# A change to a kernel

A Trainium2 kernel in Tile. Each change is traced through the code before it is run; then its result is given, and at the end why.

## The inputs

From the reference program:

~~~python
D_MODEL = 1024
BATCH = 1
SEQ = 256
DEPTH = 2
GRID_W = 64
CTX_LEN = 256
HEAD_DIM = D_MODEL // 16
FNET_GROUPS = 4
FNET_GROUP_DIM = D_MODEL // 8
FNET_WIDTH = FNET_GROUPS * FNET_GROUP_DIM
RET_HEADS = 4
RET_QK_DIM = HEAD_DIM
RET_V_DIM = 2 * HEAD_DIM
RET_CHUNK = 128
EVEN_SPLITS = (FNET_WIDTH,
               FNET_WIDTH + RET_HEADS * RET_QK_DIM,
               FNET_WIDTH + 2 * RET_HEADS * RET_QK_DIM,
               FNET_WIDTH + 2 * RET_HEADS * RET_QK_DIM + RET_HEADS * RET_V_DIM)
EVEN_IN_WIDTH = FNET_WIDTH + 2 * RET_HEADS * RET_QK_DIM + 2 * RET_HEADS * RET_V_DIM
EVEN_OUT_WIDTH = FNET_WIDTH + RET_HEADS * RET_V_DIM
DIFF_HEADS = 8
DIFF_V_DIM = 2 * HEAD_DIM
ODD_IN_WIDTH = 3 * DIFF_HEADS * 2 * HEAD_DIM
ODD_OUT_WIDTH = DIFF_HEADS * DIFF_V_DIM
Q_BLOCK = 128
ROPE_BASE = 10000.0
FFN_DIM = 256 * ((8 * D_MODEL // 3 + 255) // 256)
N_EXPERTS = 8
TOP_K = 2
EXPERT_DIM = 7 * D_MODEL // 2
N_MOD = 6
EPS = 1e-6
~~~

The reference program's inputs, by name, type and shape:

~~~text
x: float32 [1, 256, 1024]
c: float32 [1, 1024]
ctx: float32 [1, 256, 1024]
c_ctx: float32 [1024]
w_mod: float32 [2, 1024, 6144]
b_mod: float32 [2, 6144]
w_in_even: float32 [1, 1024, 2048]
w_out_even: float32 [1, 1024, 1024]
ret_decay_fwd: float32 [1, 4]
ret_decay_bwd: float32 [1, 4]
ffn_w1: float32 [1, 1024, 2816]
ffn_w3: float32 [1, 1024, 2816]
ffn_w2: float32 [1, 2816, 1024]
w_in_odd: float32 [1, 1024, 3072]
w_out_odd: float32 [1, 1024, 1024]
q_norm_gain: float32 [1, 64]
k_norm_gain: float32 [1, 64]
lambda_q1: float32 [1, 64]
lambda_k1: float32 [1, 64]
lambda_q2: float32 [1, 64]
lambda_k2: float32 [1, 64]
subln_gain: float32 [1, 128]
w_router: float32 [1, 1024, 8]
moe_w1: float32 [1, 8, 1024, 3584]
moe_w3: float32 [1, 8, 1024, 3584]
moe_w2: float32 [1, 8, 3584, 1024]
~~~

## The kernel

This version passes the check below. Parts that the changes do not touch are left out, as marked.

~~~python
import math
from collections import deque
from contextlib import ExitStack
import numpy as np
import concourse.bacc as bacc
import concourse.bass as bass
import concourse.tile as tile
from concourse import mybir
from concourse.bass_utils import run_bass_kernel_spmd
F32 = mybir.dt.float32
F32R = mybir.dt.float32r
U32 = mybir.dt.uint32
I32 = mybir.dt.int32
AF = mybir.ActivationFunctionType
ALU = mybir.AluOpType
AX = mybir.AxisListType
P = 128
D = 1024
KT = D // P
NC = 256
T = 512
FFN = 2816
NFT = FFN // P
EXP = 8
EDIM = 3584
NF = EDIM // 512
EPS = 1e-6
RAW, RAW0, RAWF, RAW2, RAW3, WS, WS2 = 4, 5, 6, 5, 2, 3, 1
LAM_INIT = 0.8 - 0.6 * float(np.exp(-0.3))
S_DEC, S_QG, S_QGS, S_KG, S_KGS, S_SUB, S_LAM, S_BMOD, S_C, S_WR = np.cumsum(
    [0, 8, 64, 64, 64, 64, 1, 4, 96, 16])
S_END = int(S_WR) + 64
C_ID, C_RC, C_RS, C_R, C_IO, C_TRI, C_END = np.cumsum([0, 128, 128, 128, 128, 128, 128])
def program(ctx, tc, a, out, upto=99, tap=None):
    nc = tc.nc
    V, S, G, TE = nc.vector, nc.scalar, nc.gpsimd, nc.tensor
    if tap is None:
        def tap(*_):
            pass
    def pool(name, bufs=1, **kw):
        return tc.tile_pool(name=name, bufs=bufs, **kw)
# ... lines 42 to 47 left out
    xs = [early.enter_context(pool("xc", side="right")).tile([P, KT, NC], F32, name="xc"),
          keep.tile([P, KT, NC], F32, name="xl")]
    def bank(name="ps"):
        return ps.tile([P, 512], F32, tag="ps", name=name)
    def t512(name):
        return tmp.tile([P, 512], F32, tag="t", name=name, bufs=6)
    def split(hi, lo, full, eng=None):
        S.copy(hi, full)
        (eng or V).tensor_tensor(lo, full, hi.bitcast(F32), op=ALU.subtract)
    def mm3(o, wh, wl, xh, xl, first, last, **kw):
        TE.matmul(o, wh, xh, start=first, stop=False, **kw)
        TE.matmul(o, wh, xl, start=False, stop=False, **kw)
        TE.matmul(o, wl, xh, start=False, stop=last, **kw)
    small = keep.tile([P, S_END], F32, name="small")
    nc.sync.dma_start(small, a["small"])
    const = keep.tile([P, C_END], F32, name="const")
# ... lines 64 to 66 left out
    ident = const[:, C_ID:C_ID + P]
    ones = keep.tile([P, P], F32, name="ones")
    V.memset(ones, 1.0)
    ring, pairs = [], [wsp] * WS
    def buffers(*pools):
        ring[:] = [p for p, n in pools for _ in range(n)]
    def load(src):
        p = ring.pop(0)
        ring.append(p)
        t = p.tile([P, 2048], F32, tag="raw", name="raw")
        nc.sync.dma_start(t, src)
        return t
    class Stream:
        def __init__(self, ahead):
            self.todo, self.ready, self.split_, self.ahead, self.eng = deque(), deque(), deque(), ahead, V
        def add(self, *srcs):
            self.todo.extend(srcs)
        def _more(self):
            t = load(self.todo.popleft())
            self.ready.extend((t, q) for q in range(2))
        def fetch(self, n=None):
            for _ in range(n or not self.ready):
                self._more()
        def prepare(self, n):
            while len(self.split_) < n and (self.ready or self.todo):
                self.fetch()
                t, q = self.ready.popleft()
                p = pairs.pop(0)
                pairs.append(p)
                hi = p.tile([P, 1024], F32R, tag="whi", name="whi")
                lo = p.tile([P, 1024], F32R, tag="wlo", name="wlo")
                split(hi, lo, t[:, 1024 * q:1024 * (q + 1)], self.eng)
                self.split_.append((hi, lo))
        def take(self, ahead=None):
            self.prepare(1 + (self.ahead if ahead is None else ahead))
            return self.split_.popleft()
    W = Stream(1)
    seq = [(e, f) for e in range(EXP) for f in range(NF)]
    def plan_experts():
        for i, at in enumerate(seq + [None]):
            srcs = [a[n][at] for n in ("moe_w1", "moe_w3") if at]
            if i:
                srcs.append(a["moe_w2"][seq[i - 1]])
            W.add(*(b[:, 2048 * h:2048 * (h + 1)] for b in srcs for h in range(2)))
    silu_c = keep.tile([P, KT, 32], F32, name="silu_c")
    V.memset(silu_c, 0.0)
    S.activation(silu_c[:, :, 0:2], small[:, S_C:S_C + 16].rearrange("p (k s) -> p k s", s=2), AF.Silu)
    mods = [keep.tile([P, 48, 2], F32, name=f"mods{l}") for l in range(2)]
    def adaln(l, chunks):
        last = None
        def done(c, row):
            pt = bank("pt")
            for b in range(4):
                TE.transpose(pt[:, P * b:P * (b + 1)], row[:, P * b:P * (b + 1)], ident)
            red = tmp.tile([P, 4, 2], F32, tag="red", name="red", bufs=2)
            V.tensor_reduce(red, pt.rearrange("p (b j s) -> p b s j", b=4, j=4)[:, :, 0:2, :],
                            axis=AX.X, op=ALU.add)
            m = mods[l][:, 4 * c:4 * c + 4, :]
            bm = small[:, S_BMOD + 48 * l + 4 * c:S_BMOD + 48 * l + 4 * c + 4]
            V.tensor_tensor(m, red, bm.unsqueeze(2).to_broadcast([P, 4, 2]), op=ALU.add)
            if c // 2 in (1, 4):
                V.tensor_scalar_add(m, m, 1.0)
        for c in chunks:
            pm = bank("pm")
            for half in range(2):
                w = load(a["w_mod"][l, c, half]).rearrange("p (k n) -> p k n", n=512)
                for j in range(4):
                    TE.matmul(pm[32 * j:32 * j + 32, :], silu_c[:, 4 * half + j, :], w[:, j, :],
                              start=half == 0, stop=half == 1)
                if half == 0:
                    if last:
                        done(*last)
                    yield
            row = t512("row")
            S.copy(row, pm)
            last = c, row
            yield
        done(*last)
        yield
    def run(steps, n=None):
        while n is None or n > 0:
            try:
                next(steps)
            except StopIteration:
                return
            if n is not None:
                n -= 1
    def mod(l, m, kt, s):
        return mods[l][:, 8 * m + kt, s:s + 1]
    def new_acc():
        return tmp.tile([P, T], F32, tag="acc", name="acc", bufs=1)
    def add_square(acc, kt, s, eng=V):
        c = slice(NC * s, NC * (s + 1))
        if kt == 0:
            S.activation(acc[:, c], xs[s][:, kt], AF.Square)
        else:
            sq = t512("sq")[:, :NC]
            S.activation(sq, xs[s][:, kt], AF.Square)
            eng.tensor_tensor(acc[:, c], acc[:, c], sq, op=ALU.add)
    def rsqrt(r, w, scale):
        h = tmp.tile([P, 8], F32, tag="rh", name="rh", bufs=2)[:, :w]
        g = tmp.tile([P, 8], F32, tag="rg", name="rg", bufs=2)[:, :w]
        V.tensor_scalar(h, r, scale, EPS, op0=ALU.mult, op1=ALU.add)
# ... lines 170 to 172 left out
        for _ in range(3):
# ... lines 174 to 179 left out
    class Rstd:
        def __init__(self, src, n, cols):
            self.m, self.n = cols // P, n
            self.pt = bank("pt")
            for i in range(self.m):
                TE.transpose(self.pt[:, P * i:P * (i + 1)], src[:, P * i:P * (i + 1)], ident)
        def root(self):
            m = self.m
            r = tmp.tile([P, 4], F32, tag="r4", name="r4", bufs=2)[:, :m]
            V.tensor_reduce(r, self.pt[:, :P * m].rearrange("p (m q) -> p m q", q=P), axis=AX.X, op=ALU.add)
            yield
            yield from rsqrt(r, m, 1.0 / self.n)
            self.r = r
        def chain(self):
            yield from self.root()
            m, r = self.m, self.r
            self.dg = t512("dg").rearrange("p (m q) -> p m q", q=P)[:, :m]
            V.tensor_tensor(self.dg, ident.unsqueeze(1).to_broadcast([P, m, P]),
                            r.unsqueeze(2).to_broadcast([P, m, P]), op=ALU.mult)
            yield
        def get(self):
            pr = bank("pr")[:, :P * self.m]
            TE.matmul(pr, ones, self.dg.rearrange("p m q -> p (m q)"), start=True, stop=True)
            return pr
    def rstd_of(src, n, cols):
        r = Rstd(src, n, cols)
        run(r.chain())
        yield
        yield r.get()
    def modulated(l, m, rstd, kts, kinds, hhi, hlo):
        for kt in kts:
            t = t512("nt")
            cs = [slice(NC * i, NC * (i + 1)) for i in range(len(kinds))]
            for c, s in zip(cs, kinds):
                V.scalar_tensor_tensor(t[:, c], xs[s][:, kt], mod(l, m + 1, kt, s), rstd[:, c],
                                       op0=ALU.mult, op1=ALU.mult)
                yield
            for c, s in zip(cs, kinds):
                shift = mod(l, m, kt, s)
                if kt % 2:
                    S.activation(t[:, c], t[:, c], AF.Identity, bias=shift)
                    S.copy(hhi[:, kt, c], t[:, c])
                    G.tensor_tensor(hlo[:, kt, c], t[:, c], hhi[:, kt, c].bitcast(F32), op=ALU.subtract)
                else:
                    S.activation(hhi[:, kt, c], t[:, c], AF.Identity, bias=shift)
                    V.scalar_tensor_tensor(hlo[:, kt, c], t[:, c], shift, hhi[:, kt, c].bitcast(F32),
                                           op0=ALU.add, op1=ALU.subtract)
                yield
    def together(a, b):
        for _ in a:
            next(b, None)
        run(b)
    def normed_by(acc, n, cols, filler, n1, n2):
        run(filler, n1)
        steps = rstd_of(acc, n, cols)
        next(steps)
        run(filler, n2)
        return next(steps)
    def half_norms(l, m, acc):
        steps = rstd_of(acc[:, :NC], D, NC)
        next(steps)
        hhi, hlo = yield
        rstd = next(steps)
        lat = Rstd(acc[:, NC:], D, NC)
        together(modulated(l, m, rstd, range(KT), (0,), hhi[:, :, :NC], hlo[:, :, :NC]), lat.chain())
        yield
        run(modulated(l, m, lat.get(), range(KT), (1,), hhi[:, :, NC:], hlo[:, :, NC:]))
        yield
    def residual(l, m, dt, po, acc, kinds=(0, 1), eng=V):
        for i, s in enumerate(kinds):
            V.scalar_tensor_tensor(xs[s][:, dt], po[:, NC * i:NC * (i + 1)], mod(l, m, dt, s), xs[s][:, dt],
                                   op0=ALU.mult, op1=ALU.add)
            if acc is not None:
                add_square(acc, dt, s, eng)
    def token_major(hhi, hlo, banks):
        banks.extend(bank("ptm") for _ in range(4))
        for q in range(4):
            wh, wl = W.take()
            for k2 in range(2):
# ... lines 259 to 265 left out
                yield
    def transposed(po, w, hh, hl, off=0):
        wh, wl = w
        for kt in range(KT):
            c = slice(off + P * kt, off + P * (kt + 1))
            mm3(po, wh[:, c], wl[:, c], hh(kt), hl(kt), kt == 0, kt == KT - 1)
# ... lines 272 to 274 left out
    raw0_st = ExitStack()
    raw0 = raw0_st.enter_context(pool("raw0", RAW0, reuse_waits="tile"))
    buffers((raw0, RAW0), (rawp, RAW))
    acc = new_acc()
    for s in range(2):
        for kt in range(KT):
            add_square(acc, kt, s)
    first = adaln(0, (0, 2))
# ... lines 283 to 286 left out
    rstd = next(steps)
# ... lines 288 to 291 left out
    hhi = act.tile([P, KT, T], F32R, tag="hhi", name="hhi")
    hlo = act.tile([P, KT, T], F32R, tag="hlo", name="hlo")
# ... lines 294 to 306 left out
    with ExitStack() as st:
        mix = st.enter_context(pool("mix"))
        qz = {n: mix.tile([P, 4, T], F32R, name=f"qz{n}") for n in "hl"}
        for n in "hl":
            G.memset(qz[n].bitcast(F32), 0.0)
        kT = {n: mix.tile([P, 2, T], F32R, name=f"kT{n}") for n in "hl"}
        yf = mix.tile([P, 4, T], F32, name="yf")
        fch = mix.tile([P, 1280], F32R, tag="ath", name="fch")
        fcl = mix.tile([P, 1280], F32R, tag="atl", name="fcl")
        uh = mix.tile([P, 4, 512], F32R, tag="tok", name="uh", bufs=2)
        ul = mix.tile([P, 4, 512], F32R, tag="tok", name="ul", bufs=2)
        fc = load(a["four"])
        split(fch, fcl, fc[:, :1280])
        for tt, po in enumerate(fb):
# ... lines 321 to 323 left out
        def four_a(gr):
            ah = mix.tile([P, 2, T], F32R, tag="fah", name="fah")
            al = mix.tile([P, 2, T], F32R, tag="fal", name="fal")
            for s in range(2):
                pa = bank("pa")
                for t2 in range(2):
                    d = slice(P * gr, P * (gr + 1))
                    n = slice(512 * t2, 512 * (t2 + 1))
                    mm3(pa, uh[:, 2 * s + t2, d], ul[:, 2 * s + t2, d], fch[:, n], fcl[:, n], t2 == 0, t2 == 1)
                pv = pa.rearrange("p (c n) -> p c n", c=2)
                split(ah[:, :, NC * s:NC * (s + 1)], al[:, :, NC * s:NC * (s + 1)], pv)
            return ah, al
        def four_b(gr, ah, al):
            py = bank("py")
            for c in range(2):
                m = slice(1024 + P * c, 1024 + P * (c + 1))
                mm3(py, fch[:, m], fcl[:, m], ah[:, c], al[:, c], c == 0, c == 1)
            S.copy(yf[:, gr], py)
# ... lines 342 to 353 left out
        lg = mix.tile([P, 8], F32, name="lg")
        u = mix.tile([P, 8], F32, name="u")
        v2 = mix.tile([P, 8], F32, name="v2")
        w2 = mix.tile([P, 8], F32, name="w2")
        V.tensor_scalar_mul(u, dec, -1.0)
        V.tensor_tensor(u, u, dec, op=ALU.min)
# ... lines 360 to 371 left out
        masks = mix.tile([P, 4, 6, P], F32, name="masks")
        R = const[:, C_R:C_R + P]
        dist = mix.tile([P, 8, P], F32, tag="ath", name="dist")
# ... lines 375 to 380 left out
        for h in range(4):
            lf, lb = lg[:, h:h + 1], lg[:, 4 + h:5 + h]
            ex = mix.tile([P, 7, P], F32, tag="fah", name="ex")
# ... lines 384 to 399 left out
        tok = mix.tile([P, 4, 512], F32, tag="tok", name="qk", bufs=2)
        for tt, po in enumerate(qb):
# ... lines 402 to 439 left out
        vh = mix.tile([P, 4, 512], F32R, tag="tok", name="vh", bufs=2)
        vl = mix.tile([P, 4, 512], F32R, tag="tok", name="vl", bufs=2)
        for tt, po in enumerate(vb):
# ... lines 443 to 445 left out
        oms = [mix.tile([P, 2, T], F32, tag=f"fa{n}", name=f"om{n}") for n in "hl"]
# ... lines 447 to 450 left out
        def scores(h):
            ah = mix.tile([P, 1536], F32R, tag="ath", name="ah")
            al = mix.tile([P, 1536], F32R, tag="atl", name="al")
# ... lines 454 to 470 left out
        def gate(h):
            pg = bank("pg")
            transposed(pg, W.take(), lambda k: hhi[:, k], lambda k: hlo[:, k])
            sg = t512("sg")
            S.activation(sg, pg, AF.Silu)
            return sg
# ... lines 477 to 500 left out
        mh = act.tile([P, KT, T], F32R, tag="hhi", name="mh")
        ml = act.tile([P, KT, T], F32R, tag="hlo", name="ml")
        for kt in range(4):
# ... lines 504 to 508 left out
        for kt in range(4, KT):
# ... lines 510 to 512 left out
        if upto <= 3:
            return
    sf = ctx.enter_context(ExitStack())
    rawf = sf.enter_context(pool("rawf", RAWF, reuse_waits="tile"))
    buffers((rawf, RAWF), (rawp, RAW))
    for g in range(2):
        W.add(a["ffn_13"][g])
    for g in range(NFT // 2):
        if 2 * g + 2 < NFT:
            W.add(a["ffn_13"][2 * g + 2])
        W.add(a["ffn_2"][g])
        if 2 * g + 3 < NFT:
            W.add(a["ffn_13"][2 * g + 3])
    acc = new_acc()
    for dt in range(KT - 2):
        po = bank("po")
        transposed(po, W.take(), lambda k: mh[:, k], lambda k: ml[:, k])
        residual(0, 2, dt, po, acc)
    ws = [W.take() for _ in range(2)]
    for s in range(2):
        tk = slice(NC * s, NC * (s + 1))
        for i, w in enumerate(ws):
            po = bank("po")[:, :NC]
            transposed(po, w, lambda k: mh[:, k, tk], lambda k: ml[:, k, tk])
            residual(0, 2, KT - 2 + i, po, acc, (s,))
            if s == 1 and i == 0:
                norms = half_norms(0, 3, acc)
                run(norms, 1)
    tap("x0a0", xs[0])
    tap("x0a1", xs[1])
    if upto <= 4:
        return
    ad1 = adaln(1, range(0, 12))
    hhi = act.tile([P, KT, T], F32R, tag="hhi", name="hhi")
    hlo = act.tile([P, KT, T], F32R, tag="hlo", name="hlo")
    run(ad0)
    norms.send((hhi, hlo))
    acc = new_acc()
    fp = sf.enter_context(pool("ffn", 3))
    gg = []
    def ffn_hidden(ft):
        if ft >= NFT:
            return
        if ft % 2 == 0:
            gg.append(tuple(fp.tile([P, 2, T], F32R, tag=f"g{n}", name=f"g{n}") for n in "hl"))
        gh, gl = gg[-1]
        p1, p3 = bank("p1"), bank("p3")
        if ft == 0:
            ws = [W.take() for _ in range(2)]
            for s in range(2):
                tk = slice(NC * s, NC * (s + 1))
                for kt in range(KT):
                    for po, (wh, wl) in zip((p1, p3), ws):
                        c = slice(P * kt, P * (kt + 1))
                        mm3(po[:, tk], wh[:, c], wl[:, c], hhi[:, kt, tk], hlo[:, kt, tk], kt == 0, kt == KT - 1)
                run(norms, 1)
        else:
            for po in (p1, p3):
                transposed(po, W.take(), lambda k: hhi[:, k], lambda k: hlo[:, k])
        sl = t512("sl")
        S.activation(sl, p1, AF.Silu)
        V.tensor_mul(sl, sl, p3)
        split(gh[:, ft % 2], gl[:, ft % 2], sl)
    ffn_hidden(0)
    ffn_hidden(1)
    NG = NFT // 2
    for g in range(NG):
        ffn_hidden(2 * g + 2)
        gh, gl = gg[g]
        if g == NG - 3:
            buffers((rawp, RAW))
        if g == NG - 1:
            ws = [W.take() for _ in range(2)]
            for s in range(2):
                tk = slice(NC * s, NC * (s + 1))
                for dt in range(KT):
                    po = bank("po")[:, :NC]
                    wh, wl = ws[dt // 4]
                    for k in range(2):
                        c = slice(256 * (dt % 4) + P * k, 256 * (dt % 4) + P * (k + 1))
                        mm3(po, wh[:, c], wl[:, c], gh[:, k, tk], gl[:, k, tk], k == 0, k == 1)
                    residual(0, 5, dt, po, acc, (s,))
                    if s == 1 and dt == 3:
                        norms = half_norms(1, 0, acc)
                        run(norms, 1)
            break
        for dt in range(KT):
            if dt % 4 == 0:
                wh, wl = W.take()
            po = bank("po")
            for k in range(2):
                c = slice(256 * (dt % 4) + P * k, 256 * (dt % 4) + P * (k + 1))
                mm3(po, wh[:, c], wl[:, c], gh[:, k], gl[:, k], k == 0, k == 1)
            residual(0, 5, dt, po, None)
        if g > 0:
            run(ad1, 1)
        ffn_hidden(2 * g + 3)
    tap("x0b0", xs[0])
    tap("x0b1", xs[1])
    if upto <= 5:
        return
    sf.close()
    for g in range(4):
        W.add(*(a["w_in_odd"][i, g] for i in ((0, 1, 2) if g else (1, 0, 2))))
    W.add(*(a["w_out_odd"][g] for g in range(4)))
    hhi = act.tile([P, KT, T], F32R, tag="hhi", name="hhi")
    hlo = act.tile([P, KT, T], F32R, tag="hlo", name="hlo")
    run(ad1, 3)
    norms.send((hhi, hlo))
    with ExitStack() as st:
        at = st.enter_context(pool("att"))
        lp = at.tile([P, 2], F32, name="lp")
        for i in range(2):
# ... lines 626 to 629 left out
        le = at.tile([P, 2], F32, name="le")
        S.activation(le, pl[:, 0:2], AF.Exp)
        lam = at.tile([P, 1], F32, name="lam")
# ... lines 633 to 635 left out
        sub = at.tile([P, 1], F32, name="sub")
        V.tensor_scalar_mul(sub, small[:, S_SUB:S_SUB + 1], 1.0 - LAM_INIT)
        tabs = {}
        for nm, o in (("q", S_QG), ("k", S_KG)):
            t = at.tile([P, 2, 2, 64], F32, name=f"tab_{nm}")
            for i, (cc, g0) in enumerate(((C_RC, o), (C_RS, o + 64))):
                V.tensor_tensor(t[:, i], const[:, cc:cc + P].rearrange("p (t d) -> p t d", t=2),
                                small[:, g0:g0 + 64].unsqueeze(1).to_broadcast([P, 2, 64]), op=ALU.mult)
            tabs[nm] = t
        qzs = [{n: at.tile([P, 2, 2, NC], F32R, name=f"qz{n}{i}") for n in "hl"} for i in range(2)]
        for q in qzs:
            for n in "hl":
                G.memset(q[n].bitcast(F32), 0.0)
        oh = at.tile([P, KT, NC], F32R, name="oh")
        ol = at.tile([P, KT, NC], F32R, name="ol")
        def proj_halves(done):
            ws = [W.take() for _ in range(2)]
            for half in range(2):
                pb = bank("pp")
                for kt in range(KT):
                    wh, wl = ws[kt // 4]
                    c = slice(256 * (kt % 4), 256 * (kt % 4 + 1))
                    for i in range(2):
                        po = pb[:, 256 * i:256 * (i + 1)]
                        tk = slice(NC * half + P * i, NC * half + P * (i + 1))
                        kw = dict(skip_group_check=True)
                        TE.matmul(po, hhi[:, kt, tk], wh[:, c], start=kt == 0 and i == 0, stop=False, **kw)
                        TE.matmul(po, hhi[:, kt, tk], wl[:, c], start=False, stop=False, **kw)
                        TE.matmul(po, hlo[:, kt, tk], wh[:, c], start=False, stop=kt == KT - 1 and i == 1, **kw)
                if half == 0:
                    first = pb
                    yield
            done(0, first)
            done(1, pb)
            yield
        def proj(tiles, done):
            banks = [bank("pp") for _ in range(len(tiles) // 2)]
            for q in range(2):
                wh, wl = W.take()
                for k4 in range(4):
                    kt = 4 * q + k4
# ... lines 677 to 689 left out
        def normed(nm, half, po):
            sq = t512("sq")
            S.activation(sq, po, AF.Square)
            ss = tmp.tile([P, 8], F32, tag="ss", name="ss", bufs=2)
# ... lines 694 to 715 left out
        def heads(r):
            pt = bank("pt")
            for h in range(2):
                for i in range(2):
                    TE.transpose(pt[:, P * (2 * h + i):P * (2 * h + i + 1)],
                                 r[:, 256 * i + P * h:256 * i + P * (h + 1)], ident)
            return pt.rearrange("p (h t) -> p h t", h=2)
        class Group:
            def __init__(self, g):
                self.kT = {n: at.tile([P, 2, T], F32R, tag=f"kT{n}", name=f"kT{n}", bufs=2) for n in "hl"}
                self.v = {n: at.tile([P, 4, 256], F32R, tag=f"v{n}", name=f"v{n}", bufs=2) for n in "hl"}
                self.qz = qzs[g % 2]
                self.r = {}
                self.q = proj(range(2, 4), lambda half, po: self.norm("q", half, po))
                norm_k = lambda half, po: self.norm("k", half, po)
                self.k = proj(range(4), norm_k) if g else proj_halves(norm_k)
                self.vs = proj(range(4), self.values)
            def norm(self, nm, half, po):
                self.r[nm, half] = normed(nm, half, po)
            def values(self, half, po):
                pv = po.rearrange("p (t c) -> p t c", t=2)
                split(self.v["h"][:, 2 * half:2 * half + 2], self.v["l"][:, 2 * half:2 * half + 2], pv)
            def keys(self, half):
                pt = heads(self.r["k", half])
                tk = slice(NC * half, NC * (half + 1))
                split(self.kT["h"][:, :, tk], self.kT["l"][:, :, tk], pt)
            def queries(self):
                pt = heads(self.r["q", 1])
                for m in range(2):
                    rows = slice(64 * m, 64 * m + 64)
                    hi = self.qz["h"][rows, :, m]
                    S.mul(hi, pt[rows], 0.125)
                    V.scalar_tensor_tensor(self.qz["l"][rows, :, m], pt[rows], 0.125, hi.bitcast(F32),
                                           op0=ALU.mult, op1=ALU.subtract)
        class Attend:
            def __init__(self, g, grp):
                self.g, self.grp, self.probs = g, grp, {}
                self.aT = [None, None]
                self.po = None
            def scores(self, h, qt):
                es, rs_ = [], []
                qz, kT = self.grp.qz, self.grp.kT
                for m in range(2):
# ... lines 759 to 761 left out
                    mx = tmp.tile([P, 1], F32, tag="mx", name="mx", bufs=4)
                    V.tensor_reduce(mx, pS, axis=AX.X, op=ALU.max, negate=True)
                    ex = t512("ex")
                    sm = tmp.tile([P, 1], F32, tag="sm", name="sm", bufs=4)
# ... lines 766 to 773 left out
            def turn(self, h, qt):
                if qt == 0:
                    self.aT[h] = {n: at.tile([P, 4, NC], F32R, tag=f"aT{n}", name=f"aT{n}", bufs=2) for n in "hl"}
                pt = bank("pt")
                for kt in range(4):
                    TE.transpose(pt[:, P * kt:P * (kt + 1)], self.probs[h, qt][:, P * kt:P * (kt + 1)], ident)
                qs = slice(P * qt, P * (qt + 1))
                split(self.aT[h]["h"][:, :, qs], self.aT[h]["l"][:, :, qs], pt.rearrange("p (k q) -> p k q", k=4))
            def mix(self, h):
                if h == 0:
                    self.po = bank("po")
                e = slice(P * h, P * (h + 1))
                v, aT = self.grp.v, self.aT[h]
                for kt in range(4):
                    mm3(self.po[:, NC * h:NC * (h + 1)], v["h"][:, kt, e], v["l"][:, kt, e],
                        aT["h"][:, kt], aT["l"][:, kt], kt == 0, kt == 3)
            def finish(self, hs=(0, 1)):
                c = slice(NC * hs[0], NC * (hs[-1] + 1))
                n = NC * len(hs)
                sq = t512("sq")[:, :n]
                S.activation(sq, self.po[:, c], AF.Square)
                t = t512("ot")[:, :n]
                S.mul(t, self.po[:, c], sub)
                yield
                steps = rstd_of(sq, P, n)
                next(steps)
                yield
                V.tensor_mul(t, t, next(steps))
                c = slice(2 * self.g + hs[0], 2 * self.g + hs[-1] + 1)
                tv = t.rearrange("p (h t) -> p h t", t=NC)
                split(oh[:, c], ol[:, c], tv)
                yield
        def out_proj(g):
            for q in range(2):
                wh, wl = W.take()
                for b in range(2):
                    po = bank("po")
                    for i in range(2):
                        dt = 4 * q + 2 * b + i
                        for j in range(2):
                            c = slice(512 * j + P * (dt % 4), 512 * j + P * (dt % 4 + 1))
                            mm3(po[:, NC * i:NC * (i + 1)], wh[:, c], wl[:, c],
                                oh[:, 2 * g + j], ol[:, 2 * g + j], j == 0, j == 1)
                    for i in range(2):
                        residual(1, 2, 4 * q + 2 * b + i, po[:, NC * i:NC * (i + 1)], None, (1,))
                yield
        grp = Group(0)
        W.eng = G
        run(grp.k, 1)
        run(norms)
        run(grp.k)
        run(grp.q)
        run(grp.vs, 1)
        grp.queries()
        run(grp.vs, 1)
        grp.keys(0)
        run(grp.vs, 2)
        grp.keys(1)
        run(grp.vs)
        fin = iter(())
        for g in range(4):
# ... lines 835 to 868 left out
        early.close()
        raw2 = ctx.enter_context(pool("raw2", RAW2, side="right", reuse_waits="tile"))
        W.fetch(len(W.todo))
        buffers((raw2, RAW2), (rawp, RAW))
# ... lines 873 to 882 left out
        cst = keep.tile([P, EXP], F32, name="cst")
# ... lines 884 to 910 left out
        W.eng = V
        ws = [W.take(0) for _ in range(2)]
        pos = [bank("po") for _ in range(4)]
        xT = {}
        def part(j, dt):
            wh, wl = ws[dt // 4]
            c = slice(512 * j + P * (dt % 4), 512 * j + P * (dt % 4 + 1))
            po = pos[dt // 2][:, NC * (dt % 2):NC * (dt % 2 + 1)]
            f, e = j == 0 and dt % 2 == 0, j == 1 and dt % 2 == 1
            kw = dict(skip_group_check=True)
            TE.matmul(po, wh[:, c], oh[:, 6 + j], start=f, stop=False, **kw)
            TE.matmul(po, wh[:, c], ol[:, 6 + j], start=False, stop=False, **kw)
            TE.matmul(po, wl[:, c], oh[:, 6 + j], start=False, stop=e, **kw)
        def sums(dt):
            if dt % 4 == 0:
                for tt in range(2):
                    xT[tt, dt // 4] = bank("xT")
            for tt in range(2):
                x_ = xs[1][:, dt, P * tt:P * (tt + 1)]
                TE.matmul(pl[:, 8 * tt:8 * (tt + 1)], x_, wr[:, dt], start=dt == tt == 0, stop=dt == KT - 1 and tt == 1,
                          skip_group_check=True)
                TE.transpose(xT[tt, dt // 4][:, P * (dt % 4):P * (dt % 4 + 1)], x_, ident)
# ... lines 933 to 937 left out
        acc = new_acc()
# ... lines 939 to 950 left out
        for tt in range(2):
# ... lines 952 to 962 left out
    W.ahead = WS + WS2 - 1
    mo = ctx.enter_context(pool("moe"))
    rstd = mo.tile([P, 2], F32, name="rstd")
    V.tensor_copy(rstd, pss[:, 0:2])
    run(rsqrt(rstd, 2, 1.0 / D))
    lg2 = mo.tile([P, 2, EXP], F32, name="lg2")
    for tt in range(2):
# ... lines 970 to 972 left out
    io = const[:, C_IO:C_IO + P]
    m8 = mo.tile([P, 2, 8], F32, name="m8")
    ix = mo.tile([P, 2, 8], U32, name="ix")
    fx = mo.tile([P, 2, 8], F32, name="fx")
    for tt in range(2):
# ... lines 978 to 980 left out
    ohs = [mo.tile([P, 2, EXP], F32, name=f"oh{i}") for i in range(2)]
    sel = mo.tile([P, 2, EXP], F32, name="sel")
# ... lines 983 to 985 left out
    V.tensor_add(sel, ohs[0], ohs[1])
    run(ad1)
    tri = const[:, C_TRI:C_TRI + P]
    pk = bank("pk")
# ... lines 990 to 992 left out
    rk = mo.tile([P, 2, EXP], F32, name="rk")
    V.scalar_tensor_tensor(rk, pk[:, 0:16].rearrange("p (t e) -> p t e", t=2), 1.0, sel, op0=ALU.add, op1=ALU.mult)
    V.tensor_scalar_add(rk, rk, -1.0)
    def one_hots(dst, base, experts):
        for e in experts:
            for tt in range(2):
                if base:
                    V.tensor_scalar(dst[:, tt, e], io, float(base), rk[:, tt, e:e + 1],
                                    op0=ALU.add, op1=ALU.is_equal)
                else:
                    V.tensor_scalar(dst[:, tt, e], io, rk[:, tt, e:e + 1], None, op0=ALU.is_equal)
    hot = mo.tile([P, 2, EXP, P], F32R, name="hot")
    one_hots(hot, 0, range(2))
    tm = {n: mo.tile([P, 2, D], F32R, name=f"tm{n}") for n in "hl"}
    for b in range(2):
        for tt in range(2):
            c = slice(512 * b, 512 * (b + 1))
            t = t512("tm")
            S.mul(t, xT[tt, b], rstd[:, tt:tt + 1])
            split(tm["h"][:, tt, c], tm["l"][:, tt, c], t, G)
    W.prepare(2)
    comb = mo.tile([P, 2, EXP], F32, name="comb")
    most_i = mo.tile([P, 1], I32, name="most_i")
    def gates():
        one_hots(hot, 0, range(2, EXP))
        g2 = mo.tile([P, 2, 2], F32, name="g2")
        V.tensor_tensor(g2[:, :, 1], m8[:, :, 1], m8[:, :, 0], op=ALU.subtract)
        S.activation(g2[:, :, 1], g2[:, :, 1], AF.Exp)
        V.tensor_scalar_add(g2[:, :, 0], g2[:, :, 1], 1.0)
        V.reciprocal(g2[:, :, 0], g2[:, :, 0])
        V.tensor_mul(g2[:, :, 1], g2[:, :, 1], g2[:, :, 0])
        for tt in range(2):
            V.tensor_scalar_mul(comb[:, tt], ohs[0][:, tt], g2[:, tt, 0:1])
            V.scalar_tensor_tensor(comb[:, tt], ohs[1][:, tt], g2[:, tt, 1:2], comb[:, tt], op0=ALU.mult, op1=ALU.add)
        tap("comb", comb)
        pc = bank("pc")
        for tt in range(2):
            TE.matmul(pc[:, 0:8], ones, sel[:, tt], start=tt == 0, stop=tt == 1)
        mc = mo.tile([P, 1], F32, name="mc")
        V.tensor_reduce(mc, pc[:, 0:8], axis=AX.X, op=ALU.max)
        V.tensor_copy(most_i, mc)
    pT = mo.tile([P, 2, NC], F32R, name="pT")
    gs = mo.tile([P, EXP], F32, name="gs")
    def slots_back(p2):
        pt = bank("pt")
        for i in range(4):
            e, tt = 2 * p2 + i // 2, i % 2
            TE.transpose(pt[:, P * i:P * (i + 1)], hot[:, tt, e].bitcast(F32), ident)
        S.copy(pT, pt.rearrange("p (e t) -> p e t", e=2))
        pg = bank("pg")
        for e in range(2):
            for tt in range(2):
                TE.matmul(pg[:, e:e + 1], hot[:, tt, 2 * p2 + e].bitcast(F32), comb[:, tt, 2 * p2 + e:2 * p2 + e + 1],
                          start=tt == 0, stop=tt == 1)
        V.tensor_copy(gs[:, 2 * p2:2 * p2 + 2], pg[:, 0:2])
    ep = ctx.enter_context(pool("exp"))
    def gather(p2, eng=G):
        res = {n: ep.tile([P, KT, 2 * P], F32R, tag=f"x{n}", name=f"x{n}") for n in "hl"}
        sl = hot[:, :, 2 * p2:2 * p2 + 2]
        for d2 in range(KT // 2):
            pg = bank("pg")
            for i in range(2):
                dt = 2 * d2 + i
                po = pg[:, NC * i:NC * (i + 1)]
                for n in "hl":
                    for tt in range(2):
                        TE.matmul(po, tm[n][:, tt, P * dt:P * (dt + 1)], sl[:, tt].rearrange("p e s -> p (e s)"),
                                  start=n == "h" and tt == 0, stop=n == "l" and tt == 1)
            t = t512("xg")
            for i in range(2):
                dt = 2 * d2 + i
                V.tensor_scalar(t[:, NC * i:NC * (i + 1)], pg[:, NC * i:NC * (i + 1)], mod(1, 4, dt, 1), mod(1, 3, dt, 1),
                                op0=ALU.mult, op1=ALU.add)
            d = slice(2 * d2, 2 * d2 + 2)
            split(res["h"][:, d], res["l"][:, d], t.rearrange("p (k s) -> p k s", k=2), eng)
        return res
    def experts(x0, then=None):
        xg, py, gTs = {}, {}, {}
        def hidden(po, e):
            c = slice(P * (e % 2), P * (e % 2 + 1))
            xh, xl = xg[e // 2]["h"], xg[e // 2]["l"]
            for q in range(4):
                wh, wl = W.take()
                for k2 in range(2):
                    kt = 2 * q + k2
                    w = slice(512 * k2, 512 * (k2 + 1))
                    TE.matmul(po, xh[:, kt, c], wh[:, w], start=kt == 0, stop=False)
                    TE.matmul(po, xh[:, kt, c], wl[:, w], start=False, stop=False)
                    TE.matmul(po, xl[:, kt, c], wh[:, w], start=False, stop=kt == KT - 1)
        def turn(i, sl):
            pt = bank("pt")
            for k in range(4):
                TE.transpose(pt[:, P * k:P * (k + 1)], sl[:, P * k:P * (k + 1)], ident)
            gT = {n: ep.tile([P, 4, P], F32R, tag=f"g{n}", name=f"g{n}") for n in "hl"}
            split(gT["h"], gT["l"], pt.rearrange("p (k s) -> p k s", k=4))
            gTs[i] = gT
        def finish(i):
            e, f = seq[i]
            if f == 0:
                py[e] = [bank("py") for _ in range(2)]
            gT = gTs.pop(i)
            for ft in range(4):
                wh, wl = W.take()
                for n in range(2):
                    c = slice(512 * n, 512 * (n + 1))
                    first, last = f == 0 and ft == 0, f == NF - 1 and ft == 3
                    TE.matmul(py[e][n], gT["h"][:, ft], wh[:, c], start=first, stop=False)
                    TE.matmul(py[e][n], gT["h"][:, ft], wl[:, c], start=False, stop=False)
                    TE.matmul(py[e][n], gT["l"][:, ft], wh[:, c], start=False, stop=last)
        def rows(e):
            yh = ep.tile([P, D], F32R, tag="yh", name="yh")
            yl = ep.tile([P, D], F32R, tag="yl", name="yl")
            for n in range(2):
                c = slice(512 * n, 512 * (n + 1))
                S.mul(yh[:, c], py[e][n], gs[:, e:e + 1])
                V.scalar_tensor_tensor(yl[:, c], py[e][n], gs[:, e:e + 1], yh[:, c].bitcast(F32),
                                       op0=ALU.mult, op1=ALU.subtract)
            return yh, yl
        def scatter(e, yh, yl):
            for dt in range(KT):
                po = bank("po")[:, :NC]
                c = slice(P * dt, P * (dt + 1))
                TE.matmul(po, yh[:, c], pT[:, e % 2], start=True, stop=False)
                TE.matmul(po, yl[:, c], pT[:, e % 2], start=False, stop=True)
                residual(1, 5, dt, po, None, (1,))
        xg[0] = x0
        prev = None
        for i, (e, f) in enumerate(seq):
            p1, p3 = bank("p1"), bank("p3")
            hidden(p1, e)
            if i == 0 and then:
                then()
            if prev is not None:
                turn(i - 1, prev)
            if i and f == 1 and e:
                scatter(e - 1, *done)
            hidden(p3, e)
            prev = t512("sl")
            S.activation(prev, p1, AF.Silu)
            V.tensor_mul(prev, prev, p3)
            if f == NF - 1 and e % 2 == 1 and e < EXP - 1:
                xg[e // 2 + 1] = gather(e // 2 + 1)
            if i:
                finish(i - 1)
                if f == 0:
                    done = rows(e - 1)
            if f == 2 and e % 2 == 0:
                slots_back(e // 2)
        turn(len(seq) - 1, prev)
        finish(len(seq) - 1)
        scatter(EXP - 1, *rows(EXP - 1))
    experts(gather(0, V), gates)
    most = nc.values_load(most_i[0:1, 0:1], min_val=0, max_val=NC)
    with tc.If(most > P):
        one_hots(hot, P, range(EXP))
        plan_experts()
        experts(gather(0))
    nc.sync.dma_start(out, xs[1].rearrange("p k t -> p (k t)"))
def constants():
    c = np.zeros((P, C_END), np.float32)
    c[:, C_ID:C_ID + P] = np.eye(P)
    tok = np.arange(256)
    inv = 10000.0 ** (-np.arange(16) / 16)
    ang = np.concatenate([(tok // 64)[:, None] * inv, (tok % 64)[:, None] * inv], 1)
    cos, sin = np.cos(ang), np.sin(ang)
    rc = np.concatenate([cos, cos], 1).reshape(2, P, 64)
    rs = np.concatenate([-sin, sin], 1).reshape(2, P, 64)
    c[:, C_RC:C_RC + P] = rc.transpose(1, 0, 2).reshape(P, P)
    c[:, C_RS:C_RS + P] = rs.transpose(1, 0, 2).reshape(P, P)
    i = np.arange(P)
    c[:, C_R:C_R + P] = i[None, :] - i[:, None]
    c[:, C_IO:C_IO + P] = i[None, :]
    c[:, C_TRI:C_TRI + P] = i[:, None] < i[None, :]
    f = np.zeros((P, 2048), np.float32)
    n = np.arange(256)
    th = 2 * np.pi * ((n[:, None] * n[None, :]) % 256) / 256
    cs = np.concatenate([np.cos(th), np.sin(th)], 1).reshape(2, P, 512)
    f[:, :1024] = cs.transpose(1, 0, 2).reshape(P, 1024)
    th = 2 * np.pi * ((i[:, None] * i[None, :]) % P) / P
    sc = 1.0 / math.sqrt(256 * 128)
    f[:, 1024:1152] = sc * np.cos(th)
    f[:, 1152:1280] = -sc * np.sin(th)
    return c, f
def lay_out(inputs):
    g = {k: np.asarray(v) for k, v in inputs.items()}
    def cont(v):
        return np.ascontiguousarray(v)
    def kmajor(w, halves=2):
        n = w.shape[1] // 512
        k = KT // halves
        return cont(w.reshape(halves, k, P, n, 512).transpose(3, 0, 2, 1, 4)).reshape(n, halves, P, k * 512)
    def cmajor(w):
        n = w.shape[1] // 256
        return cont(w.reshape(KT, P, n, 2, P).transpose(2, 1, 3, 0, 4)).reshape(n, P, 2048)
# ... lines 1187 to 1218 left out
def kernel(**inputs):
    arrays = lay_out(inputs)
    nc = bacc.Bacc("TRN2", target_bir_lowering=False, num_devices=1)
    a = {n: nc.dram_tensor(n, v.shape, F32, kind="ExternalInput").ap() for n, v in arrays.items()}
    out = nc.dram_tensor("out", (P, KT * NC), F32, kind="ExternalOutput").ap()
    with tile.TileContext(nc) as tc, ExitStack() as ctx:
        program(ctx, tc, a, out)
    r = run_bass_kernel_spmd(nc, [arrays], core_ids=[0])
    y = np.asarray(r.results[0]["out"]).reshape(P, KT, NC)
    return np.ascontiguousarray(y.transpose(2, 1, 0)).reshape(1, NC, D)
~~~

## The check

Each version is built for the chip and then run in the instruction-level simulator with its race detector on. The run must end, and the outputs must be finite and agree with the reference within bounds. A version can fail by a data race, a semaphore race, a deadlock, NaN or inf, wrong values, a read of memory that it has not written, or a refusal by the build. The simulator fills memory that was never written with NaN and refuses most reads of bytes that still belong to an earlier tile. Tile gives a tile its slot at its first write; tiles of one tag take their slots in the order in which the code first writes them, while other ready work may be reordered; a deadlock over slots is found when the kernel is built. The race detector takes semaphore waits and drains, with what follows from them, as order. Queue order serves between TensorE's matmuls and transposes, except in the row-tile case below; on another engine it does not order a compute instruction's write after an earlier compute instruction's read, whatever the distance. It also counts as data races, when nothing orders them, two engines on one PSUM bank and 32-partition quadrant, reads included; two matmuls from different row tiles of one tiling mode into one bank and quadrant; and two Pool instructions in which different Q7 cores both read or both write the same 16 partitions, the cores being counted from each operand's start partition. A wait on an engine's compute instruction covers its earlier compute instructions. Most reads of SBUF or PSUM bytes last written under another tensor's name are refused, padding included.

## Change 1, to the kernel above

~~~diff
--- before.py
+++ after.py
@@ -25,7 +25,7 @@
 EDIM = 3584
 NF = EDIM // 512
 EPS = 1e-6
-RAW, RAW0, RAWF, RAW2, RAW3, WS, WS2 = 4, 5, 6, 5, 2, 3, 1
+RAW, RAW0, RAWF, RAW2, RAW3, WS, WS2 = 4, 5, 5, 5, 3, 3, 1
 LAM_INIT = 0.8 - 0.6 * float(np.exp(-0.3))
 S_DEC, S_QG, S_QGS, S_KG, S_KGS, S_SUB, S_LAM, S_BMOD, S_C, S_WR = np.cumsum(
     [0, 8, 64, 64, 64, 64, 1, 4, 96, 16])
@@ -235,13 +235,16 @@
         next(steps)
         run(filler, n2)
         return next(steps)
-    def half_norms(l, m, acc):
+    def half_norms(l, m, acc, first=0):
         steps = rstd_of(acc[:, :NC], D, NC)
         next(steps)
         hhi, hlo = yield
         rstd = next(steps)
+        run(modulated(l, m, rstd, range(first), (0,), hhi[:, :, :NC], hlo[:, :, :NC]))
+        if first:
+            yield
         lat = Rstd(acc[:, NC:], D, NC)
-        together(modulated(l, m, rstd, range(KT), (0,), hhi[:, :, :NC], hlo[:, :, :NC]), lat.chain())
+        together(modulated(l, m, rstd, range(first, KT), (0,), hhi[:, :, :NC], hlo[:, :, :NC]), lat.chain())
         yield
         run(modulated(l, m, lat.get(), range(KT), (1,), hhi[:, :, NC:], hlo[:, :, NC:]))
         yield
@@ -514,15 +517,15 @@
             return
     sf = ctx.enter_context(ExitStack())
     rawf = sf.enter_context(pool("rawf", RAWF, reuse_waits="tile"))
+    wsf = sf.enter_context(pool("wsf", 1, reuse_waits="tile"))
     buffers((rawf, RAWF), (rawp, RAW))
+    NG = NFT // 2
     for g in range(2):
         W.add(a["ffn_13"][g])
-    for g in range(NFT // 2):
-        if 2 * g + 2 < NFT:
-            W.add(a["ffn_13"][2 * g + 2])
-        W.add(a["ffn_2"][g])
-        if 2 * g + 3 < NFT:
-            W.add(a["ffn_13"][2 * g + 3])
+    for g in range(NG - 2):
+        W.add(*(a["ffn_13"][2 * g + 2], a["ffn_2"][g], a["ffn_13"][2 * g + 3]))
+    W.add(*(a["ffn_13"][NFT - 2 + i] for i in range(2)), *(a["ffn_2"][NG - 2 + i] for i in range(2)))
+    pairs.append(wsf)
     acc = new_acc()
     for dt in range(KT - 2):
         po = bank("po")
@@ -542,7 +545,7 @@
     tap("x0a1", xs[1])
     if upto <= 4:
         return
-    ad1 = adaln(1, range(0, 12))
+    ad1 = adaln(1, range(12))
     hhi = act.tile([P, KT, T], F32R, tag="hhi", name="hhi")
     hlo = act.tile([P, KT, T], F32R, tag="hlo", name="hlo")
     run(ad0)
@@ -575,27 +578,11 @@
         split(gh[:, ft % 2], gl[:, ft % 2], sl)
     ffn_hidden(0)
     ffn_hidden(1)
-    NG = NFT // 2
-    for g in range(NG):
+    for g in range(NG - 2):
         ffn_hidden(2 * g + 2)
         gh, gl = gg[g]
         if g == NG - 3:
             buffers((rawp, RAW))
-        if g == NG - 1:
-            ws = [W.take() for _ in range(2)]
-            for s in range(2):
-                tk = slice(NC * s, NC * (s + 1))
-                for dt in range(KT):
-                    po = bank("po")[:, :NC]
-                    wh, wl = ws[dt // 4]
-                    for k in range(2):
-                        c = slice(256 * (dt % 4) + P * k, 256 * (dt % 4) + P * (k + 1))
-                        mm3(po, wh[:, c], wl[:, c], gh[:, k, tk], gl[:, k, tk], k == 0, k == 1)
-                    residual(0, 5, dt, po, acc, (s,))
-                    if s == 1 and dt == 3:
-                        norms = half_norms(1, 0, acc)
-                        run(norms, 1)
-            break
         for dt in range(KT):
             if dt % 4 == 0:
                 wh, wl = W.take()
@@ -607,6 +594,28 @@
         if g > 0:
             run(ad1, 1)
         ffn_hidden(2 * g + 3)
+    ffn_hidden(NFT - 2)
+    run(ad1, 4)
+    ffn_hidden(NFT - 1)
+    ws = [W.take(3 - i) for i in range(4)]
+    pairs.remove(wsf)
+    for s in range(2):
+        tk = slice(NC * s, NC * (s + 1))
+        for dt in range(KT):
+            po = bank("po")[:, :NC]
+            for i in range(4):
+                wh, wl = ws[2 * (i // 2) + dt // 4]
+                gh, gl = gg[NG - 2 + i // 2]
+                c = slice(256 * (dt % 4) + P * (i % 2), 256 * (dt % 4) + P * (i % 2 + 1))
+                mm3(po, wh[:, c], wl[:, c], gh[:, i % 2, tk], gl[:, i % 2, tk], i == 0, i == 3)
+            residual(0, 5, dt, po, acc, (s,))
+            if s == 1 and dt == 2:
+                norms = half_norms(1, 0, acc, 3)
+                run(norms, 1)
+            if s == 1 and dt == 6:
+                hhi = act.tile([P, KT, T], F32R, tag="hhi", name="hhi")
+                hlo = act.tile([P, KT, T], F32R, tag="hlo", name="hlo")
+                norms.send((hhi, hlo))
     tap("x0b0", xs[0])
     tap("x0b1", xs[1])
     if upto <= 5:
@@ -615,10 +624,6 @@
     for g in range(4):
         W.add(*(a["w_in_odd"][i, g] for i in ((0, 1, 2) if g else (1, 0, 2))))
     W.add(*(a["w_out_odd"][g] for g in range(4)))
-    hhi = act.tile([P, KT, T], F32R, tag="hhi", name="hhi")
-    hlo = act.tile([P, KT, T], F32R, tag="hlo", name="hlo")
-    run(ad1, 3)
-    norms.send((hhi, hlo))
     with ExitStack() as st:
         at = st.enter_context(pool("att"))
         lp = at.tile([P, 2], F32, name="lp")
@@ -643,9 +648,6 @@
                                 small[:, g0:g0 + 64].unsqueeze(1).to_broadcast([P, 2, 64]), op=ALU.mult)
             tabs[nm] = t
         qzs = [{n: at.tile([P, 2, 2, NC], F32R, name=f"qz{n}{i}") for n in "hl"} for i in range(2)]
-        for q in qzs:
-            for n in "hl":
-                G.memset(q[n].bitcast(F32), 0.0)
         oh = at.tile([P, KT, NC], F32R, name="oh")
         ol = at.tile([P, KT, NC], F32R, name="ol")
         def proj_halves(done):
@@ -662,9 +664,10 @@
                         TE.matmul(po, hhi[:, kt, tk], wh[:, c], start=kt == 0 and i == 0, stop=False, **kw)
                         TE.matmul(po, hhi[:, kt, tk], wl[:, c], start=False, stop=False, **kw)
                         TE.matmul(po, hlo[:, kt, tk], wh[:, c], start=False, stop=kt == KT - 1 and i == 1, **kw)
+                    if half == 0 and kt in (2, 6):
+                        yield
                 if half == 0:
                     first = pb
-                    yield
             done(0, first)
             done(1, pb)
             yield
@@ -820,8 +823,13 @@
         grp = Group(0)
         W.eng = G
         run(grp.k, 1)
+        run(norms, 1)
+        run(grp.k, 1)
         run(norms)
         run(grp.k)
+        for q in qzs:
+            for n in "hl":
+                G.memset(q[n].bitcast(F32), 0.0)
         run(grp.q)
         run(grp.vs, 1)
         grp.queries()
@@ -993,16 +1001,16 @@
     rk = mo.tile([P, 2, EXP], F32, name="rk")
     V.scalar_tensor_tensor(rk, pk[:, 0:16].rearrange("p (t e) -> p t e", t=2), 1.0, sel, op0=ALU.add, op1=ALU.mult)
     V.tensor_scalar_add(rk, rk, -1.0)
-    def one_hots(dst, base, experts):
-        for e in experts:
+    hot = mo.tile([P, 2, 2, P], F32R, name="hot")
+    def one_hots(p2, base):
+        for i in range(2):
             for tt in range(2):
+                r = rk[:, tt, 2 * p2 + i:2 * p2 + i + 1]
                 if base:
-                    V.tensor_scalar(dst[:, tt, e], io, float(base), rk[:, tt, e:e + 1],
-                                    op0=ALU.add, op1=ALU.is_equal)
+                    V.tensor_scalar(hot[:, tt, i], io, float(base), r, op0=ALU.add, op1=ALU.is_equal)
                 else:
-                    V.tensor_scalar(dst[:, tt, e], io, rk[:, tt, e:e + 1], None, op0=ALU.is_equal)
-    hot = mo.tile([P, 2, EXP, P], F32R, name="hot")
-    one_hots(hot, 0, range(2))
+                    V.tensor_scalar(hot[:, tt, i], io, r, None, op0=ALU.is_equal)
+    one_hots(0, 0)
     tm = {n: mo.tile([P, 2, D], F32R, name=f"tm{n}") for n in "hl"}
     for b in range(2):
         for tt in range(2):
@@ -1014,7 +1022,6 @@
     comb = mo.tile([P, 2, EXP], F32, name="comb")
     most_i = mo.tile([P, 1], I32, name="most_i")
     def gates():
-        one_hots(hot, 0, range(2, EXP))
         g2 = mo.tile([P, 2, 2], F32, name="g2")
         V.tensor_tensor(g2[:, :, 1], m8[:, :, 1], m8[:, :, 0], op=ALU.subtract)
         S.activation(g2[:, :, 1], g2[:, :, 1], AF.Exp)
@@ -1036,19 +1043,17 @@
     def slots_back(p2):
         pt = bank("pt")
         for i in range(4):
-            e, tt = 2 * p2 + i // 2, i % 2
-            TE.transpose(pt[:, P * i:P * (i + 1)], hot[:, tt, e].bitcast(F32), ident)
+            TE.transpose(pt[:, P * i:P * (i + 1)], hot[:, i % 2, i // 2].bitcast(F32), ident)
         S.copy(pT, pt.rearrange("p (e t) -> p e t", e=2))
         pg = bank("pg")
         for e in range(2):
             for tt in range(2):
-                TE.matmul(pg[:, e:e + 1], hot[:, tt, 2 * p2 + e].bitcast(F32), comb[:, tt, 2 * p2 + e:2 * p2 + e + 1],
+                TE.matmul(pg[:, e:e + 1], hot[:, tt, e].bitcast(F32), comb[:, tt, 2 * p2 + e:2 * p2 + e + 1],
                           start=tt == 0, stop=tt == 1)
         V.tensor_copy(gs[:, 2 * p2:2 * p2 + 2], pg[:, 0:2])
     ep = ctx.enter_context(pool("exp"))
     def gather(p2, eng=G):
         res = {n: ep.tile([P, KT, 2 * P], F32R, tag=f"x{n}", name=f"x{n}") for n in "hl"}
-        sl = hot[:, :, 2 * p2:2 * p2 + 2]
         for d2 in range(KT // 2):
             pg = bank("pg")
             for i in range(2):
@@ -1056,7 +1061,7 @@
                 po = pg[:, NC * i:NC * (i + 1)]
                 for n in "hl":
                     for tt in range(2):
-                        TE.matmul(po, tm[n][:, tt, P * dt:P * (dt + 1)], sl[:, tt].rearrange("p e s -> p (e s)"),
+                        TE.matmul(po, tm[n][:, tt, P * dt:P * (dt + 1)], hot[:, tt].rearrange("p e s -> p (e s)"),
                                   start=n == "h" and tt == 0, stop=n == "l" and tt == 1)
             t = t512("xg")
             for i in range(2):
@@ -1066,7 +1071,7 @@
             d = slice(2 * d2, 2 * d2 + 2)
             split(res["h"][:, d], res["l"][:, d], t.rearrange("p (k s) -> p k s", k=2), eng)
         return res
-    def experts(x0, then=None):
+    def experts(x0, base, then=None):
         xg, py, gTs = {}, {}, {}
         def hidden(po, e):
             c = slice(P * (e % 2), P * (e % 2 + 1))
@@ -1115,6 +1120,9 @@
                 TE.matmul(po, yh[:, c], pT[:, e % 2], start=True, stop=False)
                 TE.matmul(po, yl[:, c], pT[:, e % 2], start=False, stop=True)
                 residual(1, 5, dt, po, None, (1,))
+                if e == EXP - 1 and dt % 2:
+                    nc.sync.dma_start(out[:, NC * (dt - 1):NC * (dt + 1)],
+                                      xs[1][:, dt - 1:dt + 1].rearrange("p k t -> p (k t)"))
         xg[0] = x0
         prev = None
         for i, (e, f) in enumerate(seq):
@@ -1131,6 +1139,7 @@
             S.activation(prev, p1, AF.Silu)
             V.tensor_mul(prev, prev, p3)
             if f == NF - 1 and e % 2 == 1 and e < EXP - 1:
+                one_hots(e // 2 + 1, base)
                 xg[e // 2 + 1] = gather(e // 2 + 1)
             if i:
                 finish(i - 1)
@@ -1141,13 +1150,12 @@
         turn(len(seq) - 1, prev)
         finish(len(seq) - 1)
         scatter(EXP - 1, *rows(EXP - 1))
-    experts(gather(0, V), gates)
+    experts(gather(0, V), 0, gates)
     most = nc.values_load(most_i[0:1, 0:1], min_val=0, max_val=NC)
     with tc.If(most > P):
-        one_hots(hot, P, range(EXP))
+        one_hots(0, P)
         plan_experts()
-        experts(gather(0))
-    nc.sync.dma_start(out, xs[1].rearrange("p k t -> p (k t)"))
+        experts(gather(0), P)
 def constants():
     c = np.zeros((P, C_END), np.float32)
     c[:, C_ID:C_ID + P] = np.eye(P)
~~~

### Trace

1. The diff in order.
- Constants: `RAWF` 6→5, `RAW3` 2→3.
- `half_norms` gains `first`, with an early `modulated(... range(first) ...)` and a yield.
- FFN setup: pool `wsf` (tags `whi`, `wlo`), `NG` moved up, the `W.add` order rewritten, `pairs.append(wsf)`.
- `range(0, 12)` becomes `range(12)`, which is the same.
- FFN loop: shortened to `NG - 2` trips, followed by two hidden tiles, four `ad1` steps, four held weight pairs, a merged output loop, and `norms` started at dt 2 and sent at dt 6.
- The later `hhi`/`hlo` allocation, `run(ad1, 3)` and `send` are removed.
- `G.memset` of `qzs` moves down.
- `proj_halves` yields at kt 2 and 6; the driver gains two calls.
- `hot` shrinks to [P, 2, 2, P] and is refilled per expert pair; `experts` takes `base`.
- The output DMA moves into `scatter`.

2. Stream order. NFT = 22 and NG = 11. Adds: ffn_13[0], [1]; for g = 0..8, ffn_13[2g+2], ffn_2[g], ffn_13[2g+3], so trip 8 adds 18, 8, 19; then ffn_13[20], [21], ffn_2[9], [10]. Consumption: hidden 0, 1; trips 0..8 take hidden 2g+2, two halves of ffn_2[g], hidden 2g+3; then hidden 20, 21 and four halves. Each source has two halves, and each consumer takes two. The orders agree.

3. Do four held pairs deadlock? `pairs` holds three `wsp` and one `wsf`, and one full rotation touches each entry once. `[W.take(3 - i) for i in range(4)]` prepares 4, 3, 2, 1, exactly what is left, so no fifth pair is wanted. The fourth pair's slot was last used by a pair of hidden tiles whose matmuls are already written above. `wsp`'s buffer count lies in lines left out; its list has WS = 3 entries. `pairs.remove(wsf)` comes before any further allocation, and `split_` is empty by then, so nothing of `wsf` outlives `sf.close()`. No cycle is seen.

4. Hidden tiles: the `fp` pool has 3 buffers. gg[9] is made at ft 18 and gg[10] at ft 20; gg[8] was consumed in trip 8. In the merged loop i = 0, 1 use gg[9] with ws[0] or ws[1], and i = 2, 3 use gg[10] with ws[2] or ws[3]: `2 * (i // 2) + dt // 4`. `mm3` starts at i 0 and stops at i 3, in one bank from column 0. `residual(..., (s,))` has i = 0 there, so it reads columns 0..255. Both kinds are covered, and dt 0 initialises `acc` per half.

5. `ad1` step count. Formerly trips 1..9 gave 9 steps plus 3, making 12. Now trips 1..8 give 8 plus 4, making 12. Chunk c finishes at step 2c+3, so chunks 0..3 (shift and scale of layer 1) finish by step 9, before `send`. Eight steps end on a full chunk, and so do twelve; no `pm` bank stays open.

6. The `norms` protocol. At s 1, dt 2, `acc[:, :NC]` is complete and `run(norms, 1)` builds `dg` and stops at `hhi, hlo = yield`. Four `sq` tiles (dt 3..6) follow before `get()`; with `dg` that is five of six `t` slots. At dt 6, `send` makes `pr`, writes kt 0..2 of the first column half, and yields because `first` is 3. The old `hhi` and `hlo` were last read by hidden 21, already written. xs[0] is final since s 0.

7. Does projection read unwritten `hhi`? `run(grp.k, 1)` uses kt 0..2 of columns 0..255: written. `run(norms, 1)` transposes `acc[:, NC:]`, complete after dt 7, and writes kt 3..7. The next `grp.k` step uses kt 3..6. `run(norms)` then writes columns 256..511 for all kt, and the rest of `grp.k` reads kt 7 and half 1. Every read follows its write. For `half_norms(0, 3, acc)` with first = 0, the added run is empty and there is no extra yield, so its sequence is unchanged.

8. Banks in that stretch: `pr` is held while `po` (dt 7), `pl`, `pp` and `pt` come and go, about five; the Trainium skill's PSUM page gives eight banks. The `pp` accumulation starts once, at kt 0 and i 0, and the intervening transposes go to other live banks. The `ps` pool's count is left out, but no hold here is longer than eight allocations.

9. Moved memsets. `qzs` is first partially written in `grp.queries()`, after `run(grp.q)`. `done` for q calls `normed` (partly left out), whose arguments do not carry `qzs`. The memsets stand before `run(grp.q)`, so zeros come first. They start at partition 0 on all lanes, hence each core writes its own partitions.

10. `hot` reuse. Pair 0 is written before `gather(0)` and read by `slots_back(0)` at e 0, f 2. At e 1, f 6 `one_hots(1, base)` overwrites it, then `gather(1)` reads it, and `slots_back(1)` runs at e 2, f 2. The last refill is at e 5 for pair 3, read at e 6, f 2. `pT` of pair 0 is last used by `scatter(1)` at e 2, f 1, before `slots_back(1)`. No reader wants a pair after its replacement. The overflow pass writes pair 0 with base P, then refills with P; `rk` is never altered. Removing the refill in `gates` leaves no unwritten entry. The indices `hot[:, i % 2, i // 2]` match tt and e.

11. Output DMAs. At e 7, odd dt, columns 256(dt-1)..256(dt+1) go out after both residuals, giving four DMAs over all 2048 columns. In the overflow pass they are written again: is the DRAM write ordered? The second pass's residual rewrites `xs[1][:, dt]`, which the first DMA reads, so VectorE must wait for that DMA's completion semaphore. The DMA page of the Trainium skill says the full increment means the data has landed. The second DMA then waits for VectorE. The chain closes the write-write pair. Without overflow the first set is the final result.

12. Space. FFN phase: one raw tile less (8192 B), `wsf` adds 2 × 4096 B: even. MoE phase: raw3 +8192, `hot` 8192→2048, net +2048. A sum, assuming `act` and `att` are closed by then: keep about 15380, tmp about 14660, rawp 32768, wsp 24576, raw2 40960, raw3 24576, a WS2 pair 8192, mo about 21250, exp 28672: about 211034 B. The SBUF page gives about 208 KiB. It fits by less than 2 KB, though the pools' openings are partly left out.

13. Weighing. No ordering or indexing fault was found. The riskiest new access is the projection's read of a partly filled `hhi`, closed by the matching yields at kt 2 and kt 6; the second output write is closed by the residual's wait. What remains is the thin space margin in MoE with unseen pool lines. The forecast is a pass.

Verdict before the run: it passes the check (chance of passing: 82 in 100).

### Result

The version passed the check.

## Why change 1 passed

A near version read memory that it had not written, or went out of bounds:

~~~text
RuntimeError: Attempt to read data for sbuf tensor mods1_87 (id: 13) accessed memory that's partially uninitialized
~~~

From that version to this one:

~~~diff
--- before.py
+++ after.py
@@ -596,5 +596,5 @@
         ffn_hidden(2 * g + 3)
     ffn_hidden(NFT - 2)
-    run(ad1, 2)
+    run(ad1, 4)
     ffn_hidden(NFT - 1)
     ws = [W.take(3 - i) for i in range(4)]
~~~

The easiest break is the `adaln` step budget. Chunk c is completed at step 2c+3, when the next chunk's first step runs `done`. Before the change, trips 1 to 9 gave 9 steps and `run(ad1, 3)` made 12. Now trips 1 to 8 give 8 and `run(ad1, 4)` restores 12. That completes chunks 0 to 4 (chunk 4 at step 11) and leaves chunk 5 one step away. The unseen group loop therefore starts from the same state as in the passing kernel.

The near version had `run(ad1, 2)`, so 10 steps: chunks 0 to 3 only, chunk 3 at step 9. Those cover columns 0 to 15, all that `half_norms(1, 0, acc, 3)` reads, so its early send was not starved. Its message names `mods1`, a partly unwritten tensor. The reader stands in lines left out: it takes `mods[1][:, 8 * 4:8 * 5, 1:2]`, columns 32 to 39, written by chunks 8 and 9. The message does not name the instruction, and the group loop's `ad1` steps are left out. The rule, from the check and the message, is that a generator's writes must be issued before their reader; Tile orders only what has been written in the code.

On a chip. No chip run of this version is shown, and a pass in the simulator leaves that open.

The trace in hindsight. Step 5 decided it: "8 plus 4, making 12" recounts correctly, as do the bank and chunk counts there. It followed the readers only as far as chunks 0 to 3; the later chunks were not traced, and the near version failed there. Step 13 named another access as riskiest. No step's conclusion is false, but the slot count in step 6 leaves out the `row` of chunk 5, a tile of the same tag `t` that is unread until `ad1` step 13, so six of the six slots can be held, not five. Steps 3, 8 and 9 lean on left-out lines (the `wsp` and `ps` counts, `normed`), and step 12 rests on an assumed set of open pools, though its total of 211034 recounts. The pass settles those doubts for the build and the simulator: space, slots and banks sufficed.

To carry over. When a loop that advances a generator is shortened, recount the total steps before each later reader, and list which slices the last step completes, including those read well after the changed block.
